# A change to a kernel

A Trainium2 kernel in raw Bass. Each change is traced through the code before it is run; then its result is given, and at the end why.

## The inputs

From the reference program:

~~~python
D_MODEL = 1024
BATCH = 1
SEQ = 1024
DEPTH = 1
GDN_HEADS = 4
GDN_HEAD_DIM = 128
GDN_WIDTH = GDN_HEADS * GDN_HEAD_DIM
CONV_WIDTH = 4
CHUNK = 64
SWA_HEADS = 8
SWA_HEAD_DIM = 64
SWA_WIDTH = SWA_HEADS * SWA_HEAD_DIM
DILATED_PATTERNS = ((128, 1), (512, 4), (2048, 16))
NUM_BUCKETS = 32
MAX_DISTANCE = 2048
MIX_WIDTH = GDN_WIDTH + SWA_WIDTH
IN_SIZES = (GDN_WIDTH, GDN_WIDTH, GDN_WIDTH, GDN_WIDTH, GDN_HEADS, GDN_HEADS,
            SWA_WIDTH, SWA_WIDTH, SWA_WIDTH)
IN_COLS = sum(IN_SIZES)
D_FF = ((-(-8 * D_MODEL // 3)) + 255) // 256 * 256
RMS_EPS = 1e-6
DEPTH_2 = 2
GRID_W = 64
CTX_LEN = 256
HEAD_DIM = 64
RWKV_HEADS = 6
GQA_Q_HEADS = 6
GQA_KV_HEADS = 2
GQA_REP = GQA_Q_HEADS // GQA_KV_HEADS
NA_HEADS = 4
RWKV_W = RWKV_HEADS * HEAD_DIM
GQA_W = GQA_Q_HEADS * HEAD_DIM
GQA_KV_W = GQA_KV_HEADS * HEAD_DIM
NA_W = NA_HEADS * HEAD_DIM
D_MIX = RWKV_W + GQA_W + NA_W
DECAY_RANK = 32
ICLR_RANK = 32
D_IN = sum(_SPLIT_SIZES)
Q_BLOCK = 128
NA_WIN_ROWS = 8
def setup_inputs(seed=0):
    out = dict(first_inputs(seed))
    for name, value in second_inputs(seed + 1).items():
        if name != "x":
            out[name + "_2"] = value
    return out
def setup_inputs(seed=0):
    import zlib
    import numpy as np
    out = dict(_drawn_inputs(seed))
    spreads = {}
    factors = {'ctx_2': 8.0,
     'c_ctx_2': 5.988,
     'b_mod_2': 8.0,
     'decay_w2_2': 8.0,
     'iclr_a0_2': 3.223,
     'iclr_a2_2': 2.901,
     'rwkv_k_k_2': 28.338,
     'rwkv_k_a_2': 8.0,
     'rwkv_gn_g_2': 8.0,
     'rwkv_gn_b_2': 64.0,
     'gqa_q_norm_2': 8.0,
     'gqa_k_norm_2': 8.0,
     'na_rpb_2': 64.0,
     'ln_b_2': 4.155}
    for name, (base, spread) in spreads.items():
        noise = np.random.default_rng([zlib.crc32(name.encode()), seed]).standard_normal(out[name].shape)
        drawn = base * np.exp(spread * noise) if base else spread * noise
        out[name] = __import__('jax').numpy.asarray(drawn.astype(out[name].dtype))
    for name, factor in factors.items():
        out[name] = (out[name] * factor).astype(out[name].dtype)
    return out
~~~

## The kernel

This version passes the check below. Parts that the changes do not touch are left out, as marked.

~~~python
import numpy as np
from contextlib import ExitStack
import concourse.bass as bass
from concourse import mybir
F32 = mybir.dt.float32
ALU = mybir.AluOpType
ACT = mybir.ActivationFunctionType
AX_X = mybir.AxisListType.X
ds = bass.ds
P = 128
TOP = 53208
D = 1024
KT = D // P
SEQ = 1024
CTX = 256
TOK2 = CTX + SEQ
EPS = 1e-6
LN_EPS = 1e-5
GN_EPS = 64e-5
FF = 2816
FFT = FF // P
# ... lines 22 to 28 stand in the diff
BUCKETS, MAX_DISTANCE = 32, 2048
GELEN = SEQ + P
# ... lines 31 to 36 left out
NCONST = _at
# ... lines 38 to 77 left out
    def __init__(self, nc, ctx, name, start=0):
        self.sem = ctx.enter_context(nc.semaphore(name))
        self.planned = start
class Steps:
    def __init__(self, signal, names, iterations, by=1):
        names = names.split() if isinstance(names, str) else names
        self.sem, self.base, self.by = signal.sem, signal.planned, by
        self.index = {name: i for i, name in enumerate(names)}
        assert len(self.index) == len(names)
# ... lines 87 to 92 stand in the diff
    def __init__(self, nc, ctx, io):
        self.nc, self.io = nc, io
        self.arena = ctx.enter_context(nc.sbuf_tensor("arena", [P, TOP], F32))
        self.psum = ctx.enter_context(nc.psum_tensor("psum", [P, 8, 512], F32))
# ... lines 97 to 101 left out
        self.w_in = [Signal(nc, ctx, f"weights_in{i}") for i in range(8)]
        self.unit_used = [0] * 8
        self.moved = [Signal(nc, ctx, f"moved{i}") for i in range(24)]
        self.stages = []
        self.W = self.arena[:, 0:8192]
        self.C = self.arena[:, 8192:8192 + NCONST]
        self.free0 = 8192 + NCONST
    def const(self, name, n=None):
        a, w = CONST[name]
        if n is not None:
            return self.C[:, a + n * P:a + (n + 1) * P]
        return self.C[:, a:a + w]
# ... lines 114 to 122 left out
class Stage:
    def __init__(self, core):
        self.c = core
        core.stages.append(self)
        core.stage_end.planned += 4
        self.meet = core.stage_end.planned
    def sp(self, sp): pass
# ... lines 130 to 136 left out
class Gemm(Stage):
    def __init__(self, core, mats, pieces, segments, moving, splits, kind, unroll, out, stage=None):
        super().__init__(core)
        self.mats, self.pieces, self.moving, self.splits, self.kind = mats, pieces, moving, splits, kind
        self.U, self.out, self.stage = unroll, out, stage
        self.tok = splits[-1][1]
        self.units = unroll * len(pieces)
        self.groups = len(splits) * len(mats)
        assert self.units <= 8 and (self.groups * unroll) % 4 == 0
        self.nmm = sum(k1 - k0 for _, k0, k1 in pieces) // len(mats)
        self.loops = []
        for col, n, first in segments:
            for start, count in ((0, n - n % unroll), (n - n % unroll, n % unroll)):
                if count:
                    self.loops.append(self.plan(col + start * P, first + start, count))
    def plan(self, col, first, n):
        c, whole = self.c, max(n // self.U, 1)
        U = min(self.U, n)
# ... lines 155 to 181 left out
    def sp(self, sp):
        def body(L, it):
            for u in range(L["U"]):
                if L["iters"] > 1:
                    sp.wait_ge(L["pe"].sem, L["pe"].before(it, (u + 1 - L["U"]) * self.groups))
                for j, (m, k0, k1) in enumerate(self.pieces):
                    i = u * len(self.pieces) + j
                    col = it * (L["U"] * P) + (L["col"] + u * P)
                    sp.dma_start(self.unit(i, k1 - k0), self.mats[m][:, k0:k1, ds(col, P)]).then_inc(self.c.w_in[i].sem, 16)
        def loop(L):
            if L["before"]:
                sp.wait_ge(L["pe"].sem, L["before"])
        self.each(sp, body, loop)
# ... lines 195 to 208 left out
                                pe.wait_ge(self.c.w_in[i].sem, it * 16 + (L["w_in"][i] + 16))
# ... lines 210 to 217 left out
        at = it * (L["U"] * self.tok) + ((L["first"] + u) * self.tok + n0)
# ... lines 219 to 230 left out
                                eng.wait_ge(self.c.moved[u].sem, it * 16 + L["moved"][u])
# ... lines 232 to 266 left out
        self.stored = [self.c.moved[u].planned for u in range(8)]
        return self
class LoadTokens(Stage):
    def __init__(self, core, src, n_tiles, dst, t0, rows):
        super().__init__(core)
        self.src, self.n, self.dst, self.t0, self.rows = src, n_tiles, dst, t0, rows
        self.it = n_tiles // 2
        self.in_base = [core.moved[i].planned for i in range(2)]
        for i in range(2):
            core.moved[i].planned += 16 * self.it
        self.s_pe = Steps(core.pe, "a0 a1 b0 b1", self.it)
        self.s_act = Steps(core.act, "a0 b0", self.it)
        self.s_dve = Steps(core.dve, "a1 b1", self.it)
# ... lines 280 to 307 left out
    def __init__(self, core, src, t0, n_tiles, dst, rows):
        super().__init__(core)
        self.src, self.t0, self.n, self.dst, self.rows = src, t0, n_tiles, dst, rows
        self.base = [core.moved[i].planned for i in range(2)]
        for i in range(2):
            core.moved[i].planned += 16 * (n_tiles // 2)
        self.end = [core.moved[i].planned for i in range(2)]
        self.s_pe = Steps(core.pe, [f"t{t}" for t in range(n_tiles)], 1)
        self.s_act = Steps(core.act, [f"t{t}" for t in range(n_tiles)], 1)
        self.s_dve = Steps(core.dve, [f"t{t}" for t in range(n_tiles)], 1)
# ... lines 318 to 343 left out
    def __init__(self, core, src, dst, g, T, tmp, mode, eps, b=None, center=False):
        super().__init__(core)
        self.src, self.dst, self.g, self.b, self.T, self.tmp = src, dst, g, b, T, tmp
        self.mode, self.eps, self.center = mode, eps, center
        self.splits = [(a, min(a + 512, T)) for a in range(0, T, 512)]
        self.s_pe = Steps(core.pe, (["mean"] if center else []) + [f"sum{k}" for k in range(KT)], 1)
        self.s_act = Steps(core.act, (["mean"] if center else []) + [f"sq{k}" for k in range(KT)] + ["std"]
                           + ([f"out{k}" for k in range(KT)] if b is not None else []), 1)
        self.s_dve = Steps(core.dve, ([f"cen{k}" for k in range(KT)] if center else []) + ["inv"]
                           + [f"out{k}" for k in range(KT)], 1)
# ... lines 354 to 414 left out
        self.base = [core.moved[i].planned for i in range(3)]
        for i in range(3):
            core.moved[i].planned += 16 * GH
        self.s_pool = Steps(core.pool, "pads", 1)
        self.s_pe = Steps(core.pe, "sum0 sum1", GH)
        self.s_act = Steps(core.act, "silu0 silu1 silu2 sq0 sq1 std0 std1", GH)
        self.s_dve = Steps(core.dve, "conv0 conv1 conv2 out0 out1", GH)
# ... lines 422 to 472 left out
    def __init__(self, core, hT, w, par, beta, g, buf):
        super().__init__(core)
        self.hT, self.w, self.par, self.beta, self.g = hT, w, par, beta, g
        self.wb = buf[:, 0:64].rearrange("p (k c) -> p k c", k=KT)
        self.t = [buf[:, 64 + i * 32:96 + i * 32] for i in range(5)]
        core.moved[0].planned += 16
        self.loaded = core.moved[0].planned
        self.s_pe = Steps(core.pe, "proj", 1)
        self.s_act = Steps(core.act, "beta expa abs exp ln", 1)
        self.s_dve = Steps(core.dve, "biased pos g", 1)
# ... lines 483 to 530 left out
        at = len(names) * 512
# ... lines 532 to 534 left out
        self.s_pool = Steps(core.pool, ["kc", "qc", "vc", "g", "X0", "XT0"] + [f"mt{l}" for l in range(1, LEVELS)], GN)
        self.s_pe = Steps(core.pe, ["gates", "scores", "ktok", "vtok", "turn_A", "turn_D"]
                          + [f"{x}{l}" for l in range(1, LEVELS) for x in ("y", "x")] + ["w", "vnew", "o", "dS"], GN)
        self.s_act = Steps(core.act, ["rowexp", "eg", "exp", "kdsc", "AT", "DT"] + [f"y{l}" for l in range(1, LEVELS)]
                           + ["kbg", "kd", "vb", "w", "vnew", "o"], GN)
        self.s_dve = Steps(core.dve, ["S0", "dd", "D", "A", "bg", "kdsc", "attn", "qd"] + [f"x{l}" for l in range(1, LEVELS)] + ["S"], GN)
    def run_pool(self, pool):
        b, s, A, Dv, E = self.b, self.s_pool, self.s_act, self.s_dve, self.s_pe
# ... lines 543 to 552 left out
            pool.wait_ge(Dv.sem, Dv.at(n, "A"))
            pool.tensor_tensor(heads4(b["X"]), heads4(b["A"]), over_heads(self.c.const("lev", 0)), ALU.mult)
            pool.drain()
            pool.tensor_tensor(heads4(b["X"]), over_heads(self.c.const("ident")), heads4(b["X"]), ALU.subtract).then_inc(s.sem, 1)
            pool.wait_ge(A.sem, A.at(n, "AT"))
            pool.tensor_tensor(heads4(b["XT"]), heads4(b["AT"]), over_heads(self.c.const("levT", 0)), ALU.mult)
            pool.drain()
            pool.tensor_tensor(heads4(b["XT"]), over_heads(self.c.const("ident")), heads4(b["XT"]), ALU.subtract).then_inc(s.sem, 1)
# ... lines 561 to 563 left out
                pool.tensor_tensor(heads4(b[f"MT{l % 2}"]), heads4(b["AT"]), over_heads(self.c.const("levT", l)),
                                   ALU.mult).then_inc(s.sem, 1)
    def run_pe(self, pe):
        b, s, A, Dv, O = self.b, self.s_pe, self.s_act, self.s_dve, self.s_pool
        ps = self.c.psum
        hh = lambda name, h: b[name][:, h * P:(h + 1) * P]
        def four(bank, lhs, rhs, more=None):
# ... lines 571 to 590 left out
            pe.wait_ge(Dv.sem, Dv.at(n, "A"))
            turn(6, "A").then_inc(s.sem, 1)
# ... lines 593 to 599 left out
                four(0, lambda h: hh(f"MT{l % 2}", h), lambda h: hh("X", h)).then_inc(s.sem, 1)
# ... lines 601 to 617 left out
        b, s, E, Dv, O = self.b, self.s_act, self.s_pe, self.s_dve, self.s_pool
        ps = self.c.psum
# ... lines 620 to 628 left out
            act.copy(b["AT"], ps[:, 6, :]).then_inc(s.sem, 1)
# ... lines 630 to 647 left out
        b, s, E, A, O = self.b, self.s_dve, self.s_pe, self.s_act, self.s_pool
        ps = self.c.psum
# ... lines 650 to 665 left out
                ins = dve.scalar_tensor_tensor(out=b["A"][:, h * P:(h + 1) * P], in0=ps[:, 2, h * P:(h + 1) * P],
                                               scalar=b["bn"][:, h:h + 1], in1=b["Ds"][:, h * P:(h + 1) * P],
                                               op0=ALU.mult, op1=ALU.mult)
# ... lines 669 to 686 left out
class GdnOut(Stage):
    def __init__(self, core, mix, gate_rows, onorm, buf):
        super().__init__(core)
        self.mix, self.gate_rows, self.onorm = mix, gate_rows, onorm
        self.gate = [buf[:, i * SEQ:(i + 1) * SEQ] for i in range(2)]
        self.sq = [buf[:, (2 + i) * SEQ:(3 + i) * SEQ] for i in range(2)]
        self.base = [core.moved[i].planned for i in range(2)]
        for i in range(2):
            core.moved[i].planned += 16 * (GH // 2)
        self.s_pe = Steps(core.pe, "sum0 sum1", GH // 2)
        self.s_act = Steps(core.act, "sq0 sq1 std0 std1 gate0 gate1", GH // 2)
        self.s_dve = Steps(core.dve, "out0 out1", GH // 2)
# ... lines 699 to 711 left out
    def run_act(self, act):
        for it in range(GH // 2):
# ... lines 714 to 716 left out
            for i in range(2):
                act.wait_ge(self.s_pe.sem, self.s_pe.at(it, f"sum{i}"))
                act.activation(self.sq[i], self.c.psum[:, 2 * i:2 * i + 2, :].rearrange("p a b -> p (a b)"), ACT.Sqrt,
                               scale=1.0 / P, bias=EPS).then_inc(self.s_act.sem, 1)
            for i in range(2):
                act.wait_ge(self.c.moved[i].sem, it * 16 + self.base[i] + 16)
                act.activation(self.gate[i], self.gate[i], ACT.Silu).then_inc(self.s_act.sem, 1)
    def run_dve(self, dve):
        for it in range(GH // 2):
            for i in range(2):
                m = self.mix[:, 2 * it + i, :]
                dve.wait_ge(self.s_act.sem, self.s_act.at(it, f"gate{i}"))
                dve.reciprocal(self.sq[i], self.sq[i])
                dve.drain()
                dve.scalar_tensor_tensor(out=m, in0=m, scalar=self.onorm, in1=self.sq[i], op0=ALU.mult, op1=ALU.mult)
# ... lines 732 to 738 stand in the diff
        self.pool_bias, self.once = pool_bias, once
        self.nkt = n_k // P
# ... lines 741 to 747 stand in the diff
        self.v = R(at, n_k); at += n_k
        self.v1 = R(at, self.nkt, 2, P); at += self.nkt * 2 * P
# ... lines 750 to 771 left out
        U = range(len(self.all))
# ... lines 773 to 782 left out
    def run_pool(self, pool):
# ... lines 784 to 788 left out
        pool.drain().then_inc(self.s_ones.sem, 1)
# ... lines 790 to 798 stand in the diff
                for u, (j, t) in enumerate(self.all):
                    if u >= 2:
                        pool.wait_ge(self.s_dve.sem, self.s_dve.at(it, f"m{u - 2}"))
                    self.pool_bias(pool, j, t, self.pb[:, u % 2, :]).then_inc(self.s_pool.sem, 1)
    def run_pe(self, pe):
        ps, E, A, Dv = self.c.psum, self.s_pe, self.s_act, self.s_dve
        ident = self.c.const("ident")
        with pe.Fori(0, self.pairs) as it:
            pe.wait_ge(self.c.moved[0].sem, (it + 1) * (16 * self.nload) + self.base)
            pe.wait_ge(A.sem, A.before(it, 0))
            pe.wait_ge(Dv.sem, Dv.before(it, 0))
# ... lines 810 to 813 left out
            def qk(u):
                j, t = self.all[u]
# ... lines 816 to 831 stand in the diff
            turned = []
            qk(0)
# ... lines 834 to 857 left out
    def run_act(self, act):
        ps, E, A, Dv = self.c.psum, self.s_pe, self.s_act, self.s_dve
        with act.Fori(0, self.pairs) as it:
            def ex(u):
                w = self.widths(u)
                act.wait_ge(Dv.sem, Dv.at(it, f"m{u}"))
                if u >= 2:
                    act.wait_ge(E.sem, E.at(it, f"t{u - 2}_{self.ngroups(u - 2) - 1}"))
# ... lines 866 to 872 stand in the diff
            turned = 0
            for u in range(len(self.all)):
                w = self.widths(u)
                for g in range(self.ngroups(u)):
                    act.wait_ge(E.sem, E.at(it, f"t{u}_{g}"))
# ... lines 878 to 885 left out
    def run_dve(self, dve):
        ps, E, A, Dv = self.c.psum, self.s_pe, self.s_act, self.s_dve
        dve.wait_ge(self.s_ones.sem, self.s_ones.at(0, "ones"))
        with dve.Fori(0, self.pairs) as it:
# ... lines 890 to 898 left out
            def mx(u):
# ... lines 900 to 906 stand in the diff
                    if self.pool_bias:
                        dve.wait_ge(self.s_pool.sem, self.s_pool.at(it, f"bias{u}"))
                    if u >= 2:
                        dve.wait_ge(E.sem, E.at(it, f"t{u - 2}_{self.ngroups(u - 2) - 1}"))
                    elif u == 0:
                        dve.wait_ge(self.c.moved[0].sem, (it + 1) * (16 * self.nload) + self.base)
# ... lines 913 to 932 left out
    def __init__(self, core, rel, table, flat, band, buf):
        super().__init__(core)
        self.rel, self.table, self.flat, self.band = rel, table, flat, band
        self.r = buf[0:BUCKETS + 1, 0:BH]
        self.t = buf[0:BUCKETS + 1, 8:8 + GELEN]
        self.f = buf[0:BH, 8 + GELEN:8 + 2 * GELEN]
        self.base = core.moved[0].planned
        core.moved[0].planned += 16 * 4
        self.s_pe = Steps(core.pe, "f", 1)
        self.s_act = Steps(core.act, "f", 1)
# ... lines 943 to 963 left out
class LoadInputs(Stage):
# ... lines 965 to 976 stand in the diff
for _name, _n in PAR1.items():
    PARAM[_name] = (_at, _n)
    _at += _n
NPAR = _at
class CopyTiles(Stage):
    def __init__(self, core, dst, src):
        super().__init__(core)
        self.dst, self.src = dst, src
# ... lines 985 to 991 left out
    def __init__(self, core, cond, out):
        super().__init__(core)
        self.cond, self.out = cond, out
    def run_act(self, act):
        act.activation(self.out, self.cond, ACT.Silu)
class Modulate(Stage):
    def __init__(self, core, x, h, mod, b_mod):
        super().__init__(core)
        self.x, self.h, self.mod, self.b_mod = x, h, mod, b_mod
        self.s_dve = Steps(core.dve, "mod", 1)
    def apply(self, eng, parity):
        for k in range(parity, KT, 2):
            for which, a, b in ((1, 0, CTX), (0, CTX, TOK2)):
                scale, shift = self.mod[:, KT + k, which:which + 1], self.mod[:, k, which:which + 1]
# ... lines 1006 to 1019 left out
    def __init__(self, core, x, y, mod, parts):
        super().__init__(core)
        self.x, self.y, self.mod, self.parts = x, y, mod, parts
        self.s_act = Steps(core.act, [f"g{k}" for k in range(KT)], 1)
# ... lines 1024 to 1038 left out
RW = ["R0", "Q0", "K0", "B0", "R1", "Q1", "K1", "B1", "V", "bonus"]
class RwkvPrep(Stage):
# ... lines 1041 to 1075 left out
        def load(i, tile):
            src = self.proj[tile * P:(tile + 1) * P, :]
            for t, at, n in SEGS:
                pool.dma_start(b[f"raw{i}"][:, at:at + n], src[:, t:t + n]).then_inc(self.c.moved[i].sem, 16)
# ... lines 1080 to 1097 left out
    def run_pe(self, pe):
        b, E, A, Dv, ps = self.b, self.s_pe, self.s_act, self.s_dve, self.c.psum
        def row(bank, lhs, rhs):
            for s, (x, y) in enumerate(T3):
                ins = pe.matmul(ps[:, bank + s, 0:y - x], lhs, rhs[:, x:y], start=True, stop=True)
            return ins
# ... lines 1104 to 1121 left out
    def run_act(self, act):
# ... lines 1123 to 1126 left out
        for j in range(RT):
# ... lines 1128 to 1131 left out
            for d in range(2):
# ... lines 1133 to 1135 left out
                act.activation(b["sw"], flat(0), ACT.Sigmoid, bias=self.par("decay_w0", d * RT + j)).then_inc(A.sem, 1)
                act.wait_ge(E.sem, E.at(j, f"za{d}"))
# ... lines 1138 to 1148 stand in the diff
            if w:
                dve.drain()
# ... lines 1151 to 1157 left out
    def run_dve(self, dve):
# ... lines 1159 to 1168 left out
        for j in range(RT):
# ... lines 1170 to 1175 left out
            dve.tensor_scalar(b["kk"], b["k"], self.par("k_k", j), None, ALU.mult).then_inc(Dv.sem, 1)
# ... lines 1177 to 1181 left out
            dve.tensor_tensor(b["kk"], b["kk"], b["sq"], ALU.mult)
# ... lines 1183 to 1190 stand in the diff
                mid = ch(b["F"])[:, :, P // 2 - 1:P // 2]
                dve.tensor_tensor(b["E"], b["F"], b["sw"], ALU.subtract)
# ... lines 1193 to 1222 left out
def over3(m):
    return m.unsqueeze(1).broadcast_to([P, 3, P])
def tri(a):
    return a.rearrange("p (h t) -> p h t", h=3)
class Rwkv(Stage):
    def __init__(self, core, rw, fac, y, areas):
# ... lines 1229 to 1237 left out
                start += 384
# ... lines 1239 to 1245 stand in the diff
                prod += [f"{x}{l}_{g}" for x in ("x", "xT") if self.need(l, g, x)]
        prod += [f"{x}{d}" for x in ("G", "U", "O", "H", "TO") for d in range(2)]
        self.prod = prod
# ... lines 1249 to 1259 stand in the diff
    def need(self, l, g, x):
# ... lines 1261 to 1275 stand in the diff
            pool.drain()
            pool.tensor_tensor(self.fc[:, :, :, 0], self.fc[:, :, :, 2], self.fc[:, :, :, 1], ALU.mult)
            pool.drain()
            for d, c in ((0, n), (1, cb)):
                f = self.fac[:, d].rearrange("p j c x -> p j (c x)")
                pool.tensor_copy(self.fc[:, d, :, 1], f[:, :, ds(c * 2 + (1 - d), 1)].rearrange("p j o -> p (j o)"))
            pool.drain().then_inc(s.sem, 1)
            for g in range(4):
                for x, src, lev in (("X", "A", "lev"), ("XT", "AT", "levT")):
                    pool.wait_ge(Dv.sem, Dv.at(n, f"{src}{g}"))
                    pool.tensor_tensor(tri(b[f"{x}{g}"]), tri(b[f"{src}{g}"]), over3(self.c.const(lev, 0)), ALU.mult)
# ... lines 1287 to 1304 stand in the diff
        with pool.Fori(0, nctx) as n:
# ... lines 1306 to 1312 stand in the diff
        ident = self.c.const("ident")
# ... lines 1314 to 1329 stand in the diff
                    for j in range(3):
                        ins = pe.transpose(out[:, j * P:(j + 1) * P], b[f"{x}{d}"][:, j * P:(j + 1) * P], ident)
                    done(ins)
            def head(name, h):
                p = h % 2
                return b[name][64 * p:64 * p + 64, h // 2 * P:(h // 2 + 1) * P]
            for g in range(4):
                d = g // 2
                for p, l, r in ((f"A{g}", "QB"[d], "BQ"[d]), (f"AT{g}", "BQ"[d], "QB"[d]), (f"QK{g}", "K", "Q"),
                                (f"RK{g}", "K", "R"), (f"RB{g}", "B", "R")):
                    out = start(p)
                    for x in range(3):
                        h = 2 * x + g % 2
                        ins = pe.matmul(out[:, x * P:(x + 1) * P], head(f"{l}{d}", h), head(f"{r}{d}", h), start=True, stop=True)
                    done(ins)
            sl = lambda name, x: b[name][:, x * P:(x + 1) * P]
            for l in range(1, LEVELS):
                for g in range(4):
                    pe.wait_ge(O.sem, O.at(n, f"m{l}_{g}"))
                    if l > 1:
                        pe.wait_ge(Dv.sem, Dv.at(n, f"xT{l - 1}_{g}"))
# ... lines 1351 to 1354 left out
                for g in range(4):
                    pe.wait_ge(A.sem, A.at(n, f"y{l}_{g}"))
# ... lines 1357 to 1397 left out
            for d in range(2):
# ... lines 1399 to 1402 left out
                done(ins)
# ... lines 1404 to 1413 stand in the diff
                    ins = act.activation(dst, self.bank(p), ACT.Copy, scale=-1.0)
# ... lines 1415 to 1417 left out
    def run_dve(self, dve):
# ... lines 1419 to 1424 left out
        with dve.Fori(0, NCH) as n:
# ... lines 1426 to 1431 left out
            for p in self.prod:
# ... lines 1433 to 1445 left out
                else:
                    kind, g = p[:-1], int(p[-1])
                    dve.tensor_tensor(tri(b[p]), tri(self.bank(p)), over3(self.c.const(masks[kind][g // 2])), ALU.mult).then_inc(s.sem, 1)
class RwkvOut(Stage):
    def __init__(self, core, y, bonus, gate, mix, par, at):
        super().__init__(core)
        self.y, self.bonus, self.gate, self.mix, self.par = y, bonus, gate, mix, par
# ... lines 1453 to 1467 stand in the diff
                pe.wait_ge(st.sem, st.at(j, name))
# ... lines 1469 to 1471 left out
    def run_act(self, act):
        flat = lambda bank: self.c.psum[:, bank:bank + 3, :].rearrange("p a b -> p (a b)")[:, 0:TOK2]
        for j in range(RT):
            act.wait_ge(self.s_pe.sem, self.s_pe.at(j, "mean"))
            act.wait_ge(self.s_dve.sem, self.s_dve.before(j, 0))
            act.activation(self.m, flat(0), ACT.Copy, scale=1.0 / 64).then_inc(self.s_act.sem, 1)
# ... lines 1478 to 1480 left out
            act.activation(self.t, flat(3), ACT.Sqrt, scale=1.0 / 64, bias=GN_EPS).then_inc(self.s_act.sem, 1)
# ... lines 1482 to 1488 stand in the diff
            dve.wait_ge(self.s_act.sem, self.s_act.at(j, "gate"))
# ... lines 1490 to 1497 left out
class GqaPrep(Stage):
    def __init__(self, core, proj, kx, vx, cos, sin, rope_src, par, at):
        super().__init__(core)
        self.proj, self.kx, self.vx, self.par = proj, kx, vx, par
        R = core.region
# ... lines 1503 to 1571 left out
    def __init__(self, core, mix, tiles_rows, at, t0):
        super().__init__(core)
        self.mix, self.tr, self.t0 = mix, tiles_rows, t0
        self.g = core.region(at, 2, TOK2)
        self.base = [core.moved[i].planned for i in range(2)]
        for x in range(len(tiles_rows)):
            core.moved[x % 2].planned += 16
        n = len(tiles_rows)
        self.s_act = Steps(core.act, [f"g{x}" for x in range(n)], 1)
        self.s_dve = Steps(core.dve, [f"o{x}" for x in range(n)], 1)
# ... lines 1582 to 1595 left out
GRID, WIN_R, WIN_C = 64, 8, 16
NA_ROWS = 10
# ... lines 1598 to 1615 left out
    def __init__(self, core, pad, band):
        super().__init__(core)
        self.pad, self.band = pad, band
        core.moved[0].planned += 16
        self.end = core.moved[0].planned
# ... lines 1621 to 1632 left out
def second_block(nc, core, a, par_at, xT1):
    R = core.region
# ... lines 1635 to 1640 left out
    fac = R(at, 2, RT, NCH * 2).rearrange("p d j (c x) -> p d j c x", x=2); at += 2 * RT * NCH * 2
    h = R(at, KT, TOK2)
    x = R(at + KT * TOK2, KT, TOK2)
    h_at, big, top = at, at + 2 * KT * TOK2, TOP
    dram = lambda name, *shape: nc.dram_tensor(name, shape, F32, kind="Internal").ap()
    proj = dram("proj2", 29 * P, TOK2)
    rw = {n: dram("rw_" + n, RT * P, TOK2) for n in RW}
    y_dir = [dram(f"rwkv_y{d}", RT * P, TOK2) for d in range(2)]
    kx, vx = dram("kx", RT * P, TOK2), dram("vx", RT * P, TOK2)
# ... lines 1650 to 1655 left out
    for l in range(2):
        last = l == 1
        par = lambda name, i=0, l=l: p2[:, l, PARAM2[name][0] + i:PARAM2[name][0] + i + 1]
# ... lines 1659 to 1668 left out
        ctx_units = [] if last else [(q, [(0, CTX)]) for q in range(CTX // P)]
        units = ctx_units + [(CTX // P + t, [(0, TOK2)]) for t in range(SEQ // P)]
# ... lines 1671 to 1682 stand in the diff
                                  [[NA_TAB - 1, GRID], [127, NA_SLOTS], [1, GRID]])
                    out.append((tab[64 * r:64 * r + 64, j, :].rearrange("p (e c) -> p e c", c=GRID), src))
            return out
        def na_bias(pool, j, t, dst, nctx=len(ctx_units)):
# ... lines 1687 to 1690 left out
            kind = NA_KINDS.index(na_first(t) - 2 * t)
            return pool.tensor_tensor(dst[:, CTX:], tab[:, j, e0 * GRID:e0 * GRID + NA_KEYS], masks[:, kind, :], ALU.add)
# ... lines 1693 to 1699 stand in the diff
                  + [(6 + j, proj[(27 + j) * P:(28 + j) * P, :]) for j in range(2)], big, t0)
# ... lines 1701 to 1710 left out
def rope_tables():
    t = np.arange(SEQ)
    inv = 10000.0 ** (-np.arange(16, dtype=np.float32) / 16)
    row, col = (t // GRID).astype(np.float32), (t % GRID).astype(np.float32)
# ... lines 1715 to 1746 left out
def program(nc, a, upto=999, first=0):
    with ExitStack() as ctx:
        core = Core(nc, ctx, a)
        R = core.region
        at = core.free0
        par = R(at, NPAR)
# ... lines 1753 to 1757 left out
        big = at + 2 * KT * SEQ
# ... lines 1759 to 1765 stand in the diff
        w_in = kview(a["w_in"])
# ... lines 1767 to 1779 left out
        bias = R(big, 2, SEQ)
# ... lines 1781 to 1791 stand in the diff
             R(big, KT * SEQ)).close()
# ... lines 1793 to 1800 left out
        Norm(core, y, xT, lambda k: pcol("g_ffn_post", k), SEQ, tmp, "add", EPS)
# ... lines 1802 to 1807 stand in the diff
        def _(sp):
# ... lines 1809 to 1811 left out
        def _(pe):
            pe.nop().then_inc(core.pe.sem, CREDIT)
# ... lines 1814 to 1817 left out
        def _(act):
# ... lines 1819 to 1823 left out
        def _(dve):
# ... lines 1825 to 1829 left out
        def _(pool):
# ... lines 1831 to 1860 left out
~~~

## The check

Each version is built for the chip and then run in the instruction-level simulator with its race detector on. The run must end, and the outputs must be finite and agree with the reference within bounds. A version can fail by a data race, a semaphore race, a deadlock, NaN or inf, wrong values, a read of memory that it has not written, or a refusal by the build. The simulator fills memory that was never written with NaN and refuses most reads of bytes that still belong to an earlier tile. The race detector takes semaphore waits and drains, with what follows from them, as order. Queue order serves between TensorE's matmuls and transposes, except in the row-tile case below; on another engine it does not order a compute instruction's write after an earlier compute instruction's read, whatever the distance. It also counts as data races, when nothing orders them, two engines on one PSUM bank and 32-partition quadrant, reads included; two matmuls from different row tiles of one tiling mode into one bank and quadrant; and two Pool instructions in which different Q7 cores both read or both write the same 16 partitions, the cores being counted from each operand's start partition. A wait on an engine's compute instruction covers its earlier compute instructions. Most reads of SBUF or PSUM bytes last written under another tensor's name are refused, padding included.

## Change 1, to the kernel above

~~~diff
--- before.py
+++ after.py
@@ -22,7 +22,7 @@
 NEG = -1e30
 ALPHA = (2 * 2) ** 0.25
 DECAY_MAX = float(np.exp(-0.5))
-CREDIT = 64
+CREDIT = 1024
 GH, GN = 4, SEQ // P
 LEVELS = 7
 BH = 8
@@ -87,6 +87,8 @@
         signal.planned += by * len(names) * iterations
     def at(self, it, name):
         return it * (self.by * len(self.index)) + (self.base + self.by * (self.index[name] + 1))
+    def last(self, it, name):
+        return it * (self.by * len(self.index)) + (self.base + self.by * (self.index[name] + 1 - len(self.index)))
     def before(self, it, n):
         return it * (self.by * len(self.index)) + (self.base + self.by * n)
 class Core:
@@ -732,7 +734,8 @@
                 dve.drain()
                 dve.tensor_tensor(m, m, self.gate[i], ALU.mult).then_inc(self.s_dve.sem, 1)
 class Attention(Stage):
-    def __init__(self, core, pairs, n_q, n_k, units, bias, loads, out, at, pt_banks, pool_bias=None, once=None):
+    def __init__(self, core, pairs, n_q, n_k, units, bias, loads, out, at, sets, pt_banks,
+                 pool_bias=None, once=None):
         super().__init__(core)
         R = core.region
         self.pairs, self.n_q, self.n_k, self.units, self.bias, self.loads, self.out = pairs, n_q, n_k, units, bias, loads, out
@@ -741,7 +744,8 @@
         self.width = max(sum(n for _, n in segs) for _, segs in units)
         self.lb = -(-self.width // 512)
         self.ptb = pt_banks
-        self.ob = [b for b in range(2 * self.lb, 8) if b not in pt_banks]
+        self.sets = sets
+        self.ob = [b for b in range(sets * self.lb, 8) if b not in pt_banks]
         assert self.ob
         self.q = R(at, n_q); at += n_q
         self.k = R(at, n_k); at += n_k
@@ -790,9 +794,13 @@
         if self.once:
             pool.wait_ge(self.c.moved[1].sem, self.once_base + 16 * len(self.once))
         with pool.Fori(0, self.pairs) as it:
-            pool.wait_ge(self.s_pe.sem, self.s_pe.before(it, 0))
-            pool.wait_ge(self.s_dve.sem, self.s_dve.before(it, 0))
-            for dst, src in self.loads(it, self):
+            for x, (dst, src) in enumerate(self.loads(it, self)):
+                if x == 0:
+                    pool.wait_ge(self.s_pe.sem, self.s_pe.last(it, f"v{-(-self.nkt // 4) - 1}"))
+                if x == 1:
+                    pool.wait_ge(self.s_pe.sem, self.s_pe.last(it, f"qk{len(self.all) - 1}"))
+                if x == 3:
+                    pool.wait_ge(self.s_dve.sem, self.s_dve.last(it, f"m{len(self.all) - 1}"))
                 pool.dma_start(dst, src).then_inc(self.c.moved[0].sem, 16)
             if self.pool_bias:
                 pool.wait_ge(self.c.moved[0].sem, (it + 1) * (16 * self.nload) + self.base)
@@ -816,16 +824,16 @@
                 q, segs = self.units[t]
                 if u == 0:
                     pe.wait_ge(Dv.sem, Dv.at(it, f"v{-(-self.nkt // 4) - 1}"))
-                elif u >= 2 and self.bias:
-                    pe.wait_ge(Dv.sem, Dv.at(it, f"m{u - 2}"))
-                elif u >= 2:
-                    pe.wait_ge(A.sem, A.at(it, f"e{u - 2}"))
+                elif u >= self.sets and self.bias:
+                    pe.wait_ge(Dv.sem, Dv.at(it, f"m{u - self.sets}"))
+                elif u >= self.sets:
+                    pe.wait_ge(A.sem, A.at(it, f"e{u - self.sets}"))
                 rows = slice(64 * j, 64 * j + 64)
                 at = 0
                 for k0, n in segs:
                     while n:
                         m = min(n, 512 - at % 512)
-                        ins = pe.matmul(ps[:, u % 2 * self.lb + at // 512, at % 512:at % 512 + m],
+                        ins = pe.matmul(ps[:, u % self.sets * self.lb + at // 512, at % 512:at % 512 + m],
                                         self.q[rows, q * P:(q + 1) * P], self.k[rows, k0:k0 + m], start=True, stop=True)
                         at, k0, n = at + m, k0 + m, n - m
                 ins.then_inc(E.sem, 1)
@@ -866,7 +874,7 @@
                 if self.bias:
                     ins = act.activation(self.p[:, u % 2, 0:w], self.p[:, u % 2, 0:w], ACT.Exp, bias=self.m[:, u % 2:u % 2 + 1])
                 else:
-                    src = ps[:, u % 2 * self.lb:(u % 2 + 1) * self.lb, :].rearrange("p a b -> p (a b)")[:, 0:w]
+                    src = ps[:, u % self.sets * self.lb:(u % self.sets + 1) * self.lb, :].rearrange("p a b -> p (a b)")[:, 0:w]
                     ins = act.activation(self.p[:, u % 2, 0:w], src, ACT.Exp, bias=self.m[:, u % 2:u % 2 + 1])
                 ins.then_inc(A.sem, 1)
             ex(0)
@@ -900,7 +908,7 @@
                 j, t = self.all[u]
                 w = self.widths(u)
                 dve.wait_ge(E.sem, E.at(it, f"qk{u}"))
-                src = ps[:, u % 2 * self.lb:(u % 2 + 1) * self.lb, :].rearrange("p a b -> p (a b)")[:, 0:w]
+                src = ps[:, u % self.sets * self.lb:(u % self.sets + 1) * self.lb, :].rearrange("p a b -> p (a b)")[:, 0:w]
                 if u >= 2:
                     dve.wait_ge(A.sem, A.at(it, f"e{u - 2}"))
                 if self.bias:
@@ -965,12 +973,14 @@
     def __init__(self, core, pairs):
         super().__init__(core)
         self.pairs = pairs
-        core.moved[0].planned += 16 * len(pairs)
-        self.loaded = core.moved[0].planned
+        for i in range(len(pairs)):
+            core.moved[i].planned += 16
+        self.loaded = [core.moved[i].planned for i in range(len(pairs))]
     def run_pool(self, pool):
-        for dst, src in self.pairs:
-            pool.dma_start(dst, src).then_inc(self.c.moved[0].sem, 16)
-        pool.wait_ge(self.c.moved[0].sem, self.loaded)
+        for i, (dst, src) in enumerate(self.pairs):
+            pool.dma_start(dst, src).then_inc(self.c.moved[i].sem, 16)
+        for i in range(len(self.pairs)):
+            pool.wait_ge(self.c.moved[i].sem, self.loaded[i])
 PAR1 = {"g_mix_pre": 8, "g_mix_post": 8, "g_ffn_pre": 8, "g_ffn_post": 8, "conv_w": 48, "onorm_g": 1, "gates": 8}
 PARAM = {}
 _at = 0
@@ -1138,11 +1148,11 @@
                 act.activation(b["ic"], flat(3), ACT.Sigmoid, bias=self.par("iclr_a0", d * RT + j)).then_inc(A.sem, 1)
                 act.wait_ge(Dv.sem, Dv.at(j, f"c{d}"))
                 act.wait_ge(self.c.moved[4].sem, self.out_base + 16 * (10 * j + (5 if d else 0)))
-                for x, src, sign in ((("xR", "F", 1.0), ("xQ", "E", 1.0), ("xK", "F", -1.0)) if d == 0 else
-                                     (("xR", "E", -1.0), ("xQ", "F", -1.0), ("xK", "E", 1.0))):
-                    act.activation(b[x], b[src], ACT.Exp, scale=sign)
+                for x, src, sign in ((("xR", "F", -1.0), ("xQ", "E", -1.0), ("xK", "F", 1.0)) if d == 0 else
+                                     (("xR", "E", 1.0), ("xQ", "F", 1.0), ("xK", "E", -1.0))):
+                    act.activation(b[x], b[src], ACT.Exp, scale=sign * DECAY_MAX)
                 f = self.fac[:, d, j]
-                act.activation(f, f, ACT.Exp)
+                act.activation(f, f, ACT.Exp, scale=-DECAY_MAX)
                 act.drain().then_inc(A.sem, 1)
     def conv(self, dve, raw, dst, tile, out_rows=slice(0, P)):
         for w in range(3):
@@ -1183,8 +1193,6 @@
             dve.drain().then_inc(Dv.sem, 1)
             for d in range(2):
                 dve.wait_ge(A.sem, A.at(j, f"sw{d}"))
-                dve.tensor_scalar(b["sw"], b["sw"], -DECAY_MAX, None, ALU.mult)
-                dve.drain()
                 dve.tensor_tensor_scan(b["F"], b["one"], b["sw"], 0.0, ALU.mult, ALU.add)
                 dve.drain()
                 f = self.fac[:, d, j]
@@ -1239,7 +1247,7 @@
         assert not names, names
         self.fc = core.region(areas[-1][1], 2, RT, 3)
         prod = [f"t{x}{d}" for d in range(2) for x in "VKB"]
-        prod += [f"{x}{g}" for g in range(4) for x in ("A", "AT", "QK", "RK", "RB")]
+        prod += [f"{x}{g}" for g in range(4) for x in ("A", "AT")] + [f"{x}{g}" for g in range(4) for x in ("QK", "RK", "RB")]
         for l in range(1, LEVELS):
             prod += [f"y{l}_{g}" for g in range(4)]
             for g in range(4):
@@ -1249,11 +1257,12 @@
         self.on_act = {p: p[0] == "t" or p[0] == "y" or p[0] in "GUO" or p[:2] == "TO" for p in prod}
         self.in_base = core.moved[0].planned
         core.moved[0].planned += 160 * NCH
-        self.out_base = core.moved[1].planned
-        core.moved[1].planned += 32 * NCH
-        self.out_end = core.moved[1].planned
-        self.s_pool = Steps(core.pool, ["fac"] + [f"{x}{g}" for g in range(4) for x in ("X", "XT")]
-                            + [f"m{l}_{g}" for l in range(1, LEVELS) for g in range(4)], NCH)
+        self.stored = core.w_in[7]
+        self.out_base = self.stored.planned
+        self.stored.planned += 32 * NCH
+        self.out_end = self.stored.planned
+        self.s_pool = Steps(core.pool, ["fac"] + [f"{x}{g}" for g in range(4) for x in ("X", "XT", "m1_")]
+                            + [f"m{l}_{g}" for l in range(2, LEVELS) for g in range(4)], NCH)
         self.s_pe = Steps(core.pe, prod, NCH)
         self.s_act = Steps(core.act, [p for p in prod if self.on_act[p]], NCH)
         self.s_dve = Steps(core.dve, ["Hc0", "Hc1"] + [p for p in prod if not self.on_act[p]], NCH)
@@ -1261,15 +1270,22 @@
         return l < LEVELS - 1 or x == ("xT" if g < 2 else "x")
     def bank(self, p):
         return self.c.psum[:, self.prod.index(p) % 8, 0:384]
+    def sp(self, sp):
+        with sp.Fori(0, NCH) as n:
+            sp.wait_ge(self.s_act.sem, self.s_act.at(n, "TO1"))
+            for d in range(2):
+                dst = self.y[d].rearrange("(j p) t -> p j t", p=P)[:, :, ds(n * P, P)]
+                sp.dma_start(dst, tri(self.b[f"TO{d}"])).then_inc(self.stored.sem, 16)
     def run_pool(self, pool):
         b, s, E, A, Dv = self.b, self.s_pool, self.s_pe, self.s_act, self.s_dve
         def chunk(n, cb):
-            pool.wait_ge(E.sem, E.before(n, 0))
-            pool.wait_ge(Dv.sem, Dv.before(n, 0))
-            for d, c in ((0, n), (1, cb)):
-                for x in "RQKBV":
+            for part, step in (("KBV", "RB3"), ("RQ", "O1")):
+              pool.wait_ge(E.sem, E.last(n, step))
+              for d, c in ((0, n), (1, cb)):
+                for x in part:
                     src = self.rw[x + str(d) if x != "V" else "V"].rearrange("(j p) t -> p j t", p=P)[:, :, ds(c * P, P)]
                     pool.dma_start(tri(b[f"{x}{d}"]), src).then_inc(self.c.moved[0].sem, 16)
+            pool.wait_ge(Dv.sem, Dv.last(n, "Hc1"))
             for d, c in ((0, n), (1, cb)):
                 f = self.fac[:, d].rearrange("p j c x -> p j (c x)")
                 pool.tensor_copy(self.fc[:, d, :, 2], f[:, :, ds(c * 2 + d, 1)].rearrange("p j o -> p (j o)"))
@@ -1287,18 +1303,14 @@
                     pool.drain()
                     pool.tensor_tensor(tri(b[f"{x}{g}"]), over3(self.c.const("ident")), tri(b[f"{x}{g}"]),
                                        ALU.subtract).then_inc(s.sem, 1)
-            for l in range(1, LEVELS):
+                pool.tensor_tensor(tri(b[f"M1_{g}"]), tri(b[f"AT{g}"]), over3(self.c.const("levT", 1)),
+                                   ALU.mult).then_inc(s.sem, 1)
+            for l in range(2, LEVELS):
                 for g in range(4):
                     if l > 2:
                         pool.wait_ge(E.sem, E.at(n, f"y{l - 2}_{g}"))
                     pool.tensor_tensor(tri(b[f"M{l % 2}_{g}"]), tri(b[f"AT{g}"]), over3(self.c.const("levT", l)),
                                        ALU.mult).then_inc(s.sem, 1)
-            pool.wait_ge(A.sem, A.at(n, "TO1"))
-            pool.tensor_tensor(self.fc[:, 0, :, 2], self.fc[:, 0, :, 2], self.fc[:, 0, :, 2], ALU.mult)
-            pool.drain()
-            for d, c in ((0, n), (1, cb)):
-                dst = self.y[d].rearrange("(j p) t -> p j t", p=P)[:, :, ds(c * P, P)]
-                pool.dma_start(dst, tri(b[f"TO{d}"])).then_inc(self.c.moved[1].sem, 16)
         pool.memset(self.fc[:, :, :, :], 1.0)
         pool.drain()
         nctx = CTX // P
@@ -1306,7 +1318,7 @@
             chunk(n, (nctx - 1) - n)
         with pool.Fori(nctx, NCH) as n:
             chunk(n, (NCH + nctx - 1) - n)
-        pool.wait_ge(self.c.moved[1].sem, self.out_end)
+        pool.wait_ge(self.stored.sem, self.out_end)
     def run_pe(self, pe):
         b, s, O, A, Dv = self.b, self.s_pe, self.s_pool, self.s_act, self.s_dve
         N = len(self.prod)
@@ -1314,16 +1326,13 @@
         with pe.Fori(0, NCH) as n:
             def start(p):
                 i = self.prod.index(p)
-                old = self.prod[i - 8] if i >= 8 else None
-                if old:
-                    st = A if self.on_act[old] else Dv
-                    pe.wait_ge(st.sem, st.at(n, old))
+                old = self.prod[i - 8] if i >= 8 else self.prod[max(x for x in range(N) if x % 8 == i)]
+                st = A if self.on_act[old] else Dv
+                pe.wait_ge(st.sem, st.at(n, old) if i >= 8 else st.last(n, old))
                 return self.bank(p)
             def done(ins):
                 ins.then_inc(s.sem, 1)
             pe.wait_ge(self.c.moved[0].sem, (n + 1) * 160 + self.in_base)
-            pe.wait_ge(A.sem, A.before(n, 0))
-            pe.wait_ge(Dv.sem, Dv.before(n, 0))
             for d in range(2):
                 for x in "VKB":
                     out = start(f"t{x}{d}")
@@ -1404,10 +1413,11 @@
     def run_act(self, act):
         b, s, E = self.b, self.s_act, self.s_pe
         with act.Fori(0, NCH) as n:
-            act.wait_ge(self.c.moved[1].sem, n * 32 + self.out_base)
             for p in self.prod:
                 if not self.on_act[p]:
                     continue
+                if p == "TO0":
+                    act.wait_ge(self.stored.sem, n * 32 + self.out_base)
                 act.wait_ge(E.sem, E.at(n, p))
                 dst = b[f"Y{p[-1]}"] if p[0] == "y" else b[p]
                 if p[0] == "U":
@@ -1453,15 +1463,19 @@
         R = core.region
         self.a, self.b2, self.bo, self.g, self.t, self.m = [R(at + i * TOK2, TOK2) for i in range(6)]
         self.base = core.moved[0].planned
-        core.moved[0].planned += 64 * RT
+        core.moved[0].planned += 16 * (3 + NCH) * RT
         self.s_pe = Steps(core.pe, "mean var", RT)
         self.s_act = Steps(core.act, "mean sq std gate", RT)
         self.s_dve = Steps(core.dve, "sum cen out", RT)
     def run_pool(self, pool):
         for j in range(RT):
             pool.wait_ge(self.s_dve.sem, self.s_dve.before(j, 0))
-            for dst, src in ((self.a, self.y[0]), (self.b2, self.y[1]), (self.bo, self.bonus), (self.g, self.gate)):
+            for dst, src in ((self.a, self.y[0]), (self.bo, self.bonus), (self.g, self.gate)):
                 pool.dma_start(dst, src[j * P:(j + 1) * P, :]).then_inc(self.c.moved[0].sem, 16)
+            for n in range(NCH):
+                c = CTX // P - 1 - n if n < CTX // P else NCH + CTX // P - 1 - n
+                pool.dma_start(self.b2[:, c * P:(c + 1) * P],
+                               self.y[1][j * P:(j + 1) * P, n * P:(n + 1) * P]).then_inc(self.c.moved[0].sem, 16)
     def run_pe(self, pe):
         for j in range(RT):
             for bank, x, st, name in ((0, self.a, self.s_dve, "sum"), (3, self.t, self.s_act, "sq")):
@@ -1482,7 +1496,7 @@
             act.activation(self.g, self.g, ACT.Silu).then_inc(self.s_act.sem, 1)
     def run_dve(self, dve):
         for j in range(RT):
-            dve.wait_ge(self.c.moved[0].sem, self.base + 64 * (j + 1))
+            dve.wait_ge(self.c.moved[0].sem, self.base + 16 * (3 + NCH) * (j + 1))
             dve.tensor_tensor(self.a, self.a, self.b2, ALU.add).then_inc(self.s_dve.sem, 1)
             dve.wait_ge(self.s_act.sem, self.s_act.at(j, "mean"))
             dve.tensor_tensor(self.a, self.a, self.m, ALU.subtract).then_inc(self.s_dve.sem, 1)
@@ -1671,12 +1685,12 @@
         row = lambda base, src=proj: (lambda it: src[ds(it * P + base * P, P), :])
         out_at = lambda tile: (lambda it, rows, q0, n: h[rows, tile:tile + 3, :].rearrange("p k t -> p (k t)")[:, ds(it * TOK2 + q0, n)])
         Attention(core, 3, TOK2, TOK2, units, None,
-                  lambda it, s: [(s.q, row(13)(it)), (s.k, row(0, kx)(it)), (s.v, row(0, vx)(it))], out_at(3), big, [6])
+                  lambda it, s: [(s.v, row(0, vx)(it)), (s.q, row(13)(it)), (s.k, row(0, kx)(it))], out_at(3), big, 1, [3, 4, 5, 6])
         NaBand(core, a["rpb_pad"][l], band)
         masks = R(big, len(NA_KINDS), NA_KEYS)
         tab = R(big + len(NA_KINDS) * NA_KEYS, 2, NA_SLOTS * GRID)
         def na_loads(it, s):
-            out = [(s.q, row(21)(it)), (s.k, row(23)(it)), (s.v, row(25)(it))]
+            out = [(s.v, row(25)(it)), (s.q, row(21)(it)), (s.k, row(23)(it))]
             for j in range(2):
                 for r in range(2):
                     src = bass.AP(band.tensor, it * (2 * GRID * NA_TAB) + (j * GRID * NA_TAB + 63 + (1 - r) * 127),
@@ -1693,7 +1707,7 @@
         units = ctx_units + [(CTX // P + t, [(0, CTX), (CTX + na_first(t) * GRID, NA_KEYS)]) for t in range(SEQ // P)]
         Attention(core, 2, TOK2, TOK2, units, lambda s, u, j, t: s.pb[:, u % 2, 0:s.widths(u)], na_loads,
                   lambda it, rows, q0, n: h[rows, 6:8, :].rearrange("p k t -> p (k t)")[:, ds(it * TOK2 + q0, n)],
-                  big + len(NA_KINDS) * NA_KEYS + 2 * NA_SLOTS * GRID, [4, 5], pool_bias=na_bias,
+                  big + len(NA_KINDS) * NA_KEYS + 2 * NA_SLOTS * GRID, 2, [4, 5], pool_bias=na_bias,
                   once=[(masks.rearrange("p a b -> p (a b)"), a["na_masks"])])
         t0 = CTX if last else 0
         GateTiles(core, h, [(3 + j, proj[(18 + j) * P:(19 + j) * P, :]) for j in range(3)]
@@ -1759,7 +1773,9 @@
         proj = nc.dram_tensor("proj1", (28 * P, SEQ), F32, kind="Internal").ap()
         kview = lambda w: w.rearrange("(k p) f -> p k f", p=P)
         two = [(0, 512), (512, 1024)]
-        LoadInputs(core, [(core.C, a["consts"]), (par, a["params"])])
+        q = NCONST // 4
+        LoadInputs(core, [(core.C[:, i * q:(i + 1) * q], a["consts"][:, i * q:(i + 1) * q]) for i in range(4)]
+                   + [(par, a["params"])])
         LoadTokens(core, a["x"], SEQ // P, xT, 0, R(big, 2, D))
         tmp = R(big, 4, SEQ)
         Norm(core, xT, hT, lambda k: pcol("g_mix_pre", k), SEQ, tmp, "write", EPS)
@@ -1781,11 +1797,11 @@
         def loads(it, s):
             row = lambda x: proj[ds(it * P + (16 + x) * P, P), 0:SEQ]
             shifted = lambda j: bass.AP(band.tensor, it * (2 * P * GELEN) + (j * P * GELEN + P - 1), [[GELEN - 1, P], [1, SEQ]])
-            return [(s.q, row(0)), (s.k, row(4)), (s.v, row(8)), (bias[:, 0, :], shifted(0)), (bias[:, 1, :], shifted(1))]
+            return [(s.v, row(8)), (s.q, row(0)), (s.k, row(4)), (bias[:, 0, :], shifted(0)), (bias[:, 1, :], shifted(1))]
         units = [(t, [(0, (t + 1) * P)]) for t in range(SEQ // P)]
         Attention(core, BH // 2, SEQ, SEQ, units, lambda s, u, j, t: bias[:, j, SEQ - (t + 1) * P:SEQ], loads,
                   lambda it, rows, q0, n: mixT[rows, 4:8, :].rearrange("p k t -> p (k t)")[:, ds(it * SEQ + q0, n)],
-                  big + 2 * SEQ, [4, 5])
+                  big + 2 * SEQ, 2, [4, 5])
         y = R(big, KT, SEQ)
         tmp = R(big + KT * SEQ, 4, SEQ)
         Gemm(core, [kview(a["w_out"])], [(0, 0, KT)], [(0, KT, 0)], lambda k, n0, n1: mixT[:, k, n0:n1], two, "keep", 4,
@@ -1802,6 +1818,7 @@
         second_block(nc, core, a, par_end, xT)
         core.stages = core.stages[first:upto]
         emit(nc, core)
+    return [type(x).__name__ for x in core.stages]
 def emit(nc, core):
     with nc.Block() as block:
         @block.sync
~~~

### Trace

1. The diff, in order.
 - `CREDIT` goes from 64 to 1024 and `Steps.last` is added: it gives the count of a named step one trip earlier.
 - Attention takes `sets`. QK banks become `u % self.sets * self.lb`, the output banks `ob` follow, and the pool loads wait on `last` counts, with v loaded first.
 - LoadInputs uses one `moved[i]` per DMA.
 - RwkvPrep drops the multiply by `-DECAY_MAX` and moves it into the Exp scales.
 - Rwkv reorders `prod`, moves the stores to SP on `w_in[7]`, splits the loads, moves `m1_` in the pool order, and changes `start` and the waits at the top of the PE loop.
 - RwkvOut un-permutes y[1] with NCH small DMAs.
 - The call sites pass `sets`, `pt_banks` and new load orders. The constants are loaded in four quarters. `program` returns stage names.

2. `last` and CREDIT. At trip 0, `last` gives `base + index + 1 - len`, which is at most `base`, so it is already reached when the stage starts. At trip n it equals `at(n-1, name)`. The value must not go negative: Rwkv's `prod` has 6 + 20 + levels + 10 names. The levels give 6·4 y steps and 5·8 + 4 x steps, 68 in all, so N = 104. A credit of 1024 covers that. Closed by the arithmetic.

3. LoadInputs. There are five DMAs on `moved[0..4]`, each raised by 16 and each waited for alone. Could columns of C be left unloaded? `q = NCONST // 4` covers everything only if NCONST divides by 4. The CONST table is left out, so the printed lines show no fault.

4. Attention without bias, `sets` 1. Width 1280 gives `lb` 3, so QK uses banks 0 to 2, `pt_banks` are 3 to 6, and `ob` is `range(3, 8)` without those, [7]. QK of u=1 waits `A.at(it, "e0")`, and e0 itself waits for m0, so both readers of banks 0 to 2 are finished. The case holds for every later u. With `sets` 2 and widths up to 1024, `lb` is 2 and `ob` is [6, 7].

5. Attention loads. The v load waits for the previous trip's last `v` transpose. The q and k loads wait for the last `qk` of the previous trip, and the bias loads (x ≥ 3) for the last `m`. PE still waits for the full `(it + 1) * (16 * self.nload)`. Can DMAs of two trips mix in that count? The second trip's v load waits on PE's v step, which follows PE's wait for the whole first trip. That closes it for PE, and the pool with a bias waits too.

6. RwkvPrep. F is now the prefix sum of sigmoid instead of `-DECAY_MAX` times it. E is `F - sw`, and every Exp gets `sign * DECAY_MAX` with the sign flipped: the old `exp(F)` becomes `exp(-DECAY_MAX * F)`. `fac` gets `scale=-DECAY_MAX`. The printed operations are linear in sw, so the values agree. The scan still follows the wait for `sw{d}`.

7. Rwkv stores. SP waits for `TO1` of trip n, then stores both TO tiles. ACT waits `n * 32 + self.out_base` before TO0 of trip n, and SP cannot issue trip n's stores until ACT has passed it, so the shared count is full when it is met. Does a later weight prefetch on unit 7 meet the pool's `out_end` wait? That depends on the second block's next Gemm, whose call is left out; left open. y[1] is now in processing order: n=0,1 hold chunks 1,0, and n=2 holds chunk NCH−1. RwkvOut's `c` gives 1, 0, then NCH + 1 − 2 = NCH − 1. The count 16·(3 + NCH) matches three plus NCH DMAs.

8. Rwkv `prod` against the PE issue order. The new list is `[... for g in range(4) for x in ("A", "AT")] + [... ("QK", "RK", "RB")]`. Indices: tV0..tB1 are 0 to 5, A0 6, AT0 7, A1 8, AT1 9, A2 10, AT2 11, A3 12, AT3 13, QK0 14, RK0 15, RB0 16, QK1 17. PE's emission loop is `for g in range(4):` with `for p, l, r in ((f"A{g}", ...), (f"AT{g}", ...), (f"QK{g}", ...), (f"RK{g}", ...), (f"RB{g}", ...))`. Does the diff alter it? The hunk before it ends at offset +9 and the next, `-1404 +1413`, starts at +9, so the loop between is untouched. PE emits A0, AT0, QK0, RK0, RB0, A1, AT1.
 `done` only does `ins.then_inc(s.sem, 1)`, so a count names a position in the emission, not a product.

9. First trip, counts relative to base. After the six transposes PE is at 6. A0 in bank 6 gives 7, AT0 in bank 7 gives 8. QK0 has index 14, bank 6, and waits for DVE's A0; it gives 9.
 DVE goes by `for p in self.prod`, and its third masked product is A1 with `E.at(n, "A1")` = 9. QK0 meets that. DVE then reads `self.bank("A1")`, bank 8 % 8 = 0, which holds tV0. PE has not issued A1.

10. Is that read ordered with the other users of bank 0? ACT copies tV0 from bank 0 after count 1. DVE's read follows QK0, which waited only for DVE's A0; A0 and AT0 wait on users of banks 6 and 7 in an earlier trip. No printed wait puts ACT's copy of tV0 before DVE's read. The Trainium skill's PSUM page says two engines on one bank and quadrant collide, reads included.

11. The next product. DVE's AT1 waits for 10, met by RK0, and reads bank 1. PE's RB0 (index 16, bank 0) waits for DVE's A1 and gives 11; then A1 (bank 0, old tV0 on ACT) gives 12. PE's AT1 has index 9, bank 1, and `start` waits for `self.prod[1]`, tK0 on ACT. Nothing makes PE wait for DVE's read in AT1, so PE writes bank 1 while DVE may still read it. In bank 0, PE's A1 also overwrites RB0 before DVE has reached RB0.

12. Could PE stall instead? RB3 (index 25) waits for DVE's QK1 (index 17), which needs 18, and PE has issued 25 by then. RB1 waits for AT2, which needs 12 with 15 issued. QK2 (index 20) waits for A3, needing 13. PE's printed waits are all met, so no cycle appears.

13. Pool order: `s_pool` names X, XT, m1_ per g, and the loop emits in that order; levels from 2 follow. The M1 buffer is free, since the pool waited for the previous trip's O1.

14. Forecast. The printed attention, decay and store changes hold; the constants split and the next use of unit 7 rest on lines left out. The reordered `prod` with an unchanged PE loop makes counts and banks name different products. Wrong values would follow, but the unordered accesses to PSUM banks 0 and 1 by ACT, DVE and PE come in Rwkv's first trip on every schedule, before any output is compared. A data race is expected.

Verdict before the run: it fails with a data race (chance of passing: 4 in 100).

### Result

The version failed with a data race.

~~~text
PsumBankConflict: PSUM bank conflict (core 0): DVE READ(psum) and the earlier Activation READ(psum) both use PSUM bank 0, partitions 0-31, and nothing orders them: the earlier instruction is Activation instruction #675 and engine DVE is only synchronized with Activation instructions through #674.
Prior Instruction I-8467 : ACT TensorCopy wait:S[pe_step]>=R[Activation_tmp_8464] out=[dt.float32@arena_set+15469:[[53208, 128], [1, 384]]] in=[dt.float32@psum_set:[[4096, 128], [1, 384]]]  update:S[act_step]++1
Current Instruction I-12030 : DVE TensorTensor wait:S[pe_step]>=R[DVE_tmp_12027] out=[dt.float32@arena_set+32109:[[53208, 128], [1, 384]]] in=[dt.float32@psum_set:[[4096, 128], [1, 384]], dt.float32@arena_set+8832:[[53208, 128], [0, 3], [1, 128]]] op=AluOpType.mult  update:S[dve_step]++1
~~~

## Trying a fix

Step 8 found the fault, and step 10 this pair. ACT's TensorCopy reads tV0 from bank 0; DVE's TensorTensor is A1, index 8, bank 0, released by PE's QK0. DVE is synchronized through Activation #674, one short of #675. PE must emit in the new `prod` order.

~~~diff
--- before.py
+++ after.py
@@ -1343,8 +1343,8 @@
                 p = h % 2
                 return b[name][64 * p:64 * p + 64, h // 2 * P:(h // 2 + 1) * P]
-            for g in range(4):
+            for g, lo, hi in [(g, lo, hi) for lo, hi in ((0, 2), (2, 5)) for g in range(4)]:
                 d = g // 2
                 for p, l, r in ((f"A{g}", "QB"[d], "BQ"[d]), (f"AT{g}", "BQ"[d], "QB"[d]), (f"QK{g}", "K", "Q"),
-                                (f"RK{g}", "K", "R"), (f"RB{g}", "B", "R")):
+                                (f"RK{g}", "K", "R"), (f"RB{g}", "B", "R"))[lo:hi]:
                     out = start(p)
                     for x in range(3):
~~~

PE now emits A0, AT0 to A3, AT3, then QK0, RK0, RB0 to RB3, so each count and bank names one product again. A1 waits for ACT's tV0 before it writes bank 0, which orders DVE's read. RB3 stays the last of the group, as the KBV loads need. No count total or space changes. The remaining risk is a second fault behind this one: the early reload of `fc`, or `w_in[7]` shared with a Gemm, both resting on left-out lines. Chance of passing: 80 in 100.

The patched version passed the check.

By the diff, PE's issue order in the product loop now follows `prod`. The run shows no race there, and neither risk the forecast named shows in this check; both rested on left-out lines. The run does not show the patched version on a chip, where it was not run. The patch cures the fault, adds no wait and keeps every part of the change. Reverting the `prod` line would also match the loop, but would give up the new order.

## Why change 1 failed

The deciding rule is the check's: two engines on one PSUM bank and quadrant need an order, reads included. The Trainium skill's PSUM page also reports ScalarE and VectorE reads colliding. Before the change, `prod` listed the five products of each group in the order of PE's loop, so `start` and the readers' counts spoke of the same product. A chip would be harmed even without an overlap in time: DVE takes tV0 for A1, and PE's A1 overwrites RB0 before count 17 lets DVE read it (not run).

The trace in hindsight. The forecast was right, and steps 8 to 10 decided it.

Steps 9 and 10 lean on left-out lines for DVE's wait on `E.at(n, "A1")` and for ACT's copy. The message shows both instructions waiting on `pe_step` and reading bank 0, which supports them. Step 11's further faults, DVE's AT1 against PE in bank 1 and RB0 overwritten, were not reported by a run of their own; the patched version passes without them.

The doubt left open in step 3 (`q = NCONST // 4`) and that of step 7 (unit 7 against `out_end`) are settled for this check: the patch touches only PE's product loop, so both stand unchanged in the patched version.

To carry over. When a list that assigns PSUM banks and semaphore counts by index is reordered, compare it item by item with the order in which the producing engine issues, since the increment carries no name.
